# A change to a kernel

A Trainium2 kernel in raw Bass. Each change is traced through the code before it is run; then its result is given, and at the end why.

## The inputs

From the reference program:

~~~python
D_MODEL = 1024
BATCH = 1
SEQ = 256
DEPTH = 2
N_MIXERS = 2
N_RWKV_LAYERS = (DEPTH + 1) // 2
N_DSA_LAYERS = DEPTH // 2
N_META = 16
D_FF = 2816
NORM_EPS = 1e-6
HEAD_DIM = 64
ROPE_DIM = HEAD_DIM // 4
ROPE_THETA = 500000.0
RWKV_HEADS = D_MODEL // HEAD_DIM
D_DECAY_LORA = 64
D_AAA_LORA = 64
D_GATE_LORA = 160
RWKV_LN_EPS = 64e-5
ATT_HEADS = D_MODEL // HEAD_DIM
ATT_KV_HEADS = 4
ATT_GROUP = ATT_HEADS // ATT_KV_HEADS
IDX_HEADS = 8
IDX_DIM = 64
TOPK_MAX = 256
Q_BLOCK = 128
ATT_Q_W = ATT_HEADS * HEAD_DIM
ATT_KV_W = ATT_KV_HEADS * HEAD_DIM
IDX_Q_W = IDX_HEADS * IDX_DIM
ATT_SPLITS = (ATT_Q_W, ATT_Q_W + ATT_KV_W, ATT_Q_W + 2 * ATT_KV_W,
              ATT_Q_W + 2 * ATT_KV_W + IDX_Q_W, ATT_Q_W + 2 * ATT_KV_W + IDX_Q_W + IDX_DIM)
ATT_IN_W = ATT_Q_W + 2 * ATT_KV_W + IDX_Q_W + IDX_DIM + IDX_HEADS
DEPTH_2 = 1
HEAD_DIM_A = 64
N_HEADS_A = 8
WIDTH_A = N_HEADS_A * HEAD_DIM_A
DILATED_BRANCHES = ((128, 1), (512, 4), (2048, 16))
N_HEADS_B = 8
def setup_inputs(seed=0):
    out = dict(first_inputs(seed))
    for name, value in second_inputs(seed + 1).items():
        if name != "x":
            out[name + "_2"] = value
    return out
def setup_inputs(seed=0):
    import zlib
    import numpy as np
    out = dict(_drawn_inputs(seed))
    spreads = {}
    factors = {'rk_w1': 3.436,
     'rk_w2': 3.603,
     'rk_k_k': 3.227,
     'rk_lnx_g': 2.735,
     'at_q_g': 8.0,
     'at_k_g': 8.0,
     'norm_mix_g_2': 3.861,
     'qnorm_a_g_2': 8.0,
     'knorm_a_g_2': 7.873,
     'cq_norm_g_2': 8.0,
     'ckv_norm_g_2': 7.044,
     'qnorm_b_g_2': 8.0,
     'knorm_b_g_2': 8.0,
     'norm_ffn_g_2': 4.856}
    for name, (base, spread) in spreads.items():
        noise = np.random.default_rng([zlib.crc32(name.encode()), seed]).standard_normal(out[name].shape)
        drawn = base * np.exp(spread * noise) if base else spread * noise
        out[name] = __import__('jax').numpy.asarray(drawn.astype(out[name].dtype))
    for name, factor in factors.items():
        out[name] = (out[name] * factor).astype(out[name].dtype)
    return out
~~~

## The kernel

This version passes the check below. Parts that the changes do not touch are left out, as marked.

~~~python
import math
from contextlib import ExitStack, contextmanager
import numpy as np
import concourse.bass as bass
from concourse import mybir
F32 = mybir.dt.float32
F32R = mybir.dt.float32r
I32 = mybir.dt.int32
ALU = mybir.AluOpType
ACT = mybir.ActivationFunctionType
AX = mybir.AxisListType
D = 1024
KC = D // 128
META = 16
SEQ = 256
T = META + SEQ
FF = 2816
FC = FF // 128
# ... lines 19 to 29 left out
NEG = -1.0e30
CAP = 3.0e38
TAKEN = -3.4e38
STAGES = [
    ("f0_in", 22, 22, 2048), ("f0_dn", 16, 8, 1408),
    ("rk_k", 4, 4, 2048), ("lora_wa", 1, 1, 1024), ("rk_r", 4, 4, 2048), ("wa2", 1, 8, 1024),
    ("lora_g", 1, 1, 1280), ("rk_v", 4, 4, 2048),
    ("g2", 1, 4, 2048), ("rk_o", 4, 4, 2048),
    ("f1_in", 22, 22, 2048), ("f1_dn", 16, 8, 1408),
    ("f2_in", 22, 22, 2048), ("f2_dn", 16, 8, 1408),
    ("at_tail", 1, 1, 1024), ("at_qi", 2, 2, 2048), ("at_k", 1, 1, 2048), ("at_q", 4, 4, 2048),
# ... lines 41 to 47 stand in the diff
_u = _g = 0
for _name, _n, _m, _w in STAGES:
    U0[_name], G0[_name], UN[_name], GN[_name], UW[_name] = _u, _g, _n, _m, _w
    _u += _n
    _g += _m
UNITS = _u
RAW = 4
SPL = 2
def halves(w):
    cut = 1024 if w > 1024 else w // 2
    return (slice(0, cut), slice(cut, w))
# ... lines 59 to 71 left out
def shape_constants():
# ... lines 73 to 77 left out
    c["sel"] = np.zeros((128, 88), np.float32)
    c["sel"][np.arange(128), 30 + half] = 1.0
    for g, hd in enumerate(ROPE_ORDER):
        c["sel"][32 * g:32 * g + 32, 60 + hd] = 1.0
# ... lines 82 to 127 left out
    heads = np.repeat(np.arange(16), 64)
    rope = [4 * (g // 4) + ROPE_ORDER[g % 4] for g in np.repeat(np.arange(8), 32)]
    c["spread"] = (np.arange(16)[:, None] == np.concatenate([heads, rope])[None, :]).astype(np.float32)
# ... lines 131 to 143 left out
class Link:
# ... lines 145 to 157 left out
    def loop(self, times, per):
        first = self.n
        with self.eng.Fori(0, times) as i:
            self.i, self.per = i, per
            yield i
            assert self.n - first == per, f"steps {self.n - first}, not {per}"
# ... lines 164 to 178 left out
SPLITS = [("f0", 8), ("m0", 8), ("m1", 8), ("m2", 8), ("m3", 8), ("m4", 8), ("m5", 8), ("ro", 8),
          ("f1", 8), ("f2", 8), ("at", 8), ("f3", 8), ("b", 8), ("cq", 3), ("ckv", 1), ("ff", 8)]
X0, XM0 = {}, {}
_x = _m = 0
for _name, _n in SPLITS:
    X0[_name], XM0[_name] = _x, _m
    _x += _n
    _m += 0 if _name == "ro" else _n
NORMS = [(_name, 8) for _name in ("f0", "rk", "f1", "f2", "at", "f3", "b", "ff")]
# ... lines 188 to 192 left out
def build(nc, t):
    ctx = ExitStack()
    with ctx:
        used = [0]
        class Region:
            def __init__(self, start):
                self.here = start
            def __call__(self, name, shape, dtype=F32):
                size = 4 * int(np.prod(shape[1:]))
                x = nc.alloc_sbuf_tensor_at(name, shape, dtype, offset=self.here)
                self.here += (size + 31) // 32 * 32
                used[0] = max(used[0], self.here)
                return x
        def sem(name):
            return ctx.enter_context(nc.semaphore(name))
        keep = Region((nc.sbuf_base + 63) // 32 * 32)
        keep_at = keep.here
# ... lines 210 to 216 left out
        sel = keep("sel", [128, 88])
# ... lines 218 to 221 left out
        arena = keep.here
        xr = Region(arena)
# ... lines 224 to 226 left out
        after_x0 = xr.here
        xh[1] = xr("xh1", [128, KC, T], F32R)
        xl[1] = xr("xl1", [128, KC, T], F32R)
        after_x1 = xr.here
        ff = Region(after_x0)
        hid_h = ff("hid_h", [128, FC * T], F32R)
        hid_l = ff("hid_l", [128, FC * T], F32R)
        upg = ff("upg", [128, 2, T])
        sig = ff("sig", [128, 2, T])
        ff = Region(after_x0)
        hid2_h = ff("hid2_h", [128, 32 * SEQ], F32R)
        hid2_l = ff("hid2_l", [128, 32 * SEQ], F32R)
        act2 = ff("act2", [128, 2, 2, SEQ])
        hidf2 = ff("hidf2", [128, 2, 2, SEQ])
        outt = ff("outt", [128, KC, SEQ])
        rk = Region(after_x1)
        hn = rk("hn", [128, KC, T])
        xx = rk("xx", [128, KC, T])
        in_x2 = Region(rk.here)
        xh.append(in_x2("xh2", [128, KC, T], F32R))
        xl.append(in_x2("xl2", [128, KC, T], F32R))
        AR = Region(after_x0)("AR", [128, KC, NB, 2, BLK])
        after_ar = after_x0 + 4 * 2 * KC * TP
        r2 = Region(after_ar)
# ... lines 251 to 253 left out
        rk.here = gam_at = r2.here
        R_ = rk("R_", [128, KC, TP])
        A_ = rk("A_", [128, KC, TP])
        Gam = Region(gam_at)("Gam", [128, KC, NCH, HD])
        lh_at = rk.here
        lh = rk("lh", [128, T])
        lh_h = rk("lh_h", [128, T], F32R)
        lh_l = rk("lh_l", [128, T], F32R)
        gh = rk("gh", [80, 2, T])
        lh_end = rk.here
        gh_h = rk("gh_h", [128, 2, T], F32R)
        gh_l = rk("gh_l", [128, 2, T], F32R)
        wend = rk("wend", [128, KC, NCH])
        masks = rk("masks", [128, 7 * CH + 3 * BLK + HD])
        K_ = rk("K_", [128, KC, TP])
        bv_at = rk.here
        BV = rk("BV", [128, KC, 2, TP])
        B_, V_ = BV[:, :, 0, :], BV[:, :, 1, :]
        in_x3 = Region(bv_at)
        xh.append(in_x3("xh3", [128, KC, T], F32R))
        xl.append(in_x3("xl3", [128, KC, T], F32R))
        GG = Region(bv_at)("GG", [128, KC, NCH, HD])
        w_at = rk.here
        W_ = rk("W_", [128, KC, TP])
        bonus = Region(w_at)("bonus", [128, KC, T])
        early = Region(w_at)
# ... lines 280 to 282 left out
        assert w_at >= after_x0 + 4 * (2 * FC * T + 4 * T) and early.here <= rk.here
        in_x0 = Region(arena)
        in_x0("gn_squares", [128, KC, TP])
        kden = in_x0("kden", [128, T])
        knorm = Region(lh_at)("knorm", [128, T])
        at_top = Region(rk.here)
        wst = at_top("wst", [128, TP])
        lessk = at_top("lessk", [128, KC])
        tok4, kb, mrb, lt, uz, xt, xx3, lm, qq = [], [], [], [], [], [], [], [], []
        low_, mid, top, in_lh = Region(arena), Region(after_ar), Region(rk.here), Region(lh_at)
# ... lines 293 to 296 left out
        for p, (k_at, m_at, x_at, l_at) in enumerate(((low_,) * 4, (mid,) * 4, (mid,) * 4, (mid, in_lh, top, in_lh))):
            tok4.append(Region(four[p])(f"tok{p}", [BLK, 2, NB, 5, HD]))
            kb.append(k_at(f"kb{p}", [BLK, 2, NB, 2 * BLK]))
            mrb.append(m_at(f"mrb{p}", [BLK, 2, NB * BLK]))
            uz.append(Region(x_at.here)(f"uz{p}", [BLK, 2, NB, 2 * HD]))
# ... lines 302 to 307 left out
        in_low = Region(arena)
        S_ = [in_low(f"S{e}", [128, KC, HD]) for e in range(2)]
        assert low_.here <= after_x0 and mid.here <= gam_at and in_lh.here <= lh_end
        ds_ = Region(after_x1)
        rot_a = ds_("rot_a", [128, 128])
        cs_a = ds_("cs_a", [128, 2, T])
        cap = ds_("cap", [128, 2, T])
        qT = ds_("qT", [128, 8, SEQ])
        kT = ds_("kT", [128, 2, T])
        qiT = ds_("qiT", [128, 4, SEQ])
        kiT = ds_("kiT", [128, T])
        tailr = ds_("tailr", [128, T])
        vt = ds_("vt", [128, 3, 256])
        wit = ds_("wit", [128, 2, 8])
        rel = ds_("rel", [128, 2, 2, T])
        score = ds_("score", [128, 2, T])
        taken = [ds_(f"taken{i}", [128, 2, T]) for i in range(2)]
        m8 = ds_("m8", [128, 8])
        rcol_a = ds_("rcol_a", [128, 3, 4])
        sqk = ds_("sqk", [128, 2, T])
        sqq = ds_("sqq", [128, 8, SEQ])
        hinvk = ds_("hinvk", [128, T])
        hinvq = ds_("hinvq", [128, SEQ])
        rta = ds_("rta", [128, 2, T])
        lga = ds_("lga", [128, 2, 2, T])
        pra = ds_("pra", [128, 2, 2, T])
        prna = ds_("prna", [128, 2, 2, T])
        ptsa = ds_("ptsa", [128, 2, 2, 384])
        amin = ds_("amin", [128, 32])
        asuma = ds_("asuma", [128, 32])
        ainva = ds_("ainva", [128, 32])
        b2 = Region(after_x1)
        qka = b2("qka", [128, 8, SEQ])
        vat = b2("vat", [128, 2, 512])
        lath = b2("lath", [128, 8, SEQ], F32R)
        latl = b2("latl", [128, 8, SEQ], F32R)
        rings = b2.here
        craw = b2("craw", [128, 2, 2, SEQ])
        squares = Region(rings)("squares", [128, 8, SEQ])
        b2.here = rings + 4 * 8 * SEQ
        kr = b2("kr", [128, SEQ])
        kg = b2("kg", [128, SEQ])
        krs = b2("krs", [32, SEQ])
        lgb = Region(b2.here)("lgb", [128, 2, 2, SEQ])
        ksq = b2("ksq", [128, 4, SEQ])
        krot = b2("krot", [128, SEQ])
        qn = b2("qn", [128, 4, SEQ])
        qr = b2("qr", [128, 2, SEQ])
        qg = b2("qg", [128, 2, SEQ])
        kn = b2("kn", [128, 4, SEQ])
        krf = b2("krf", [128, 2, SEQ])
        vbt = b2("vbt", [128, 2, 512])
        hinva = b2("hinva", [16, SEQ])
        hinvb = b2("hinvb", [8, SEQ])
        prb = Region(b2.here)("prb", [128, 2, 2, SEQ])
        bt = [b2(f"bt{n}", [128, 2, SEQ]) for n in range(2)]
        cvr = b2("cvr", [128, SEQ])
        ccol = b2("ccol", [128, 2, 4])
        ccol2 = b2("ccol2", [128, 2, 4])
        fq = b2("fq", [128, 2, 8])
        fneg = b2("fneg", [128, 2, 8])
        gqk = b2("gqk", [128, 1])
        rcol_c = b2("rcol_c", [128, 2, 4])
        rcol_b = b2("rcol_b", [128, 2, 4])
        bmin = b2("bmin", [128, 32])
        bbias = b2("bbias", [128, 32])
        bsum = b2("bsum", [128, 32])
        binv = b2("binv", [128, 32])
        tb = Region(max(b2.here, after_x0 + 4 * (2 * FC * T + 12 * T)))
        bias = tb("bias", [128, 8, 256])
# ... lines 378 to 393 stand in the diff
            return sel[:, 30 - 2 * tile:30 - 2 * tile + rows]
        def row(r, rows, m):
            return ident[0:rows, r:r + 1].broadcast_to([rows, m])
        s_raw = [sem(f"raw_arrived{i}") for i in range(RAW)]
        s_hi = sem("hi_split")
        s_lo = sem("lo_split")
        s_unit = sem("unit_used")
        s_free = sem("group_drained")
        s_xm = sem("x_made")
        s_xh = sem("x_high")
        s_x = sem("x_low")
# ... lines 405 to 466 left out
        b_sqk, b_sqq, b_sumk, b_sumq = sem("k_squared"), sem("q_squared"), sem("k_summed"), sem("q_summed")
        b_qg, b_rotd, b_f, b_om = (sem("q_rope_gain"), sem("rope_added"), sem("query_factor"),
# ... lines 469 to 495 left out
        def _(sp):
# ... lines 497 to 502 left out
            def load(name):
                src, w, u0 = t["w_" + name], UW[name], U0[name]
                def body(us, i):
                    for u in us:
                        U = u0 + u
                        arrived, split = val(16 * (U // RAW), i, 16), val(2 * (U - RAW + 1), i, 8)
                        s = src[u] if i is None else src[bass.ds(i * 4 + u, 1)].rearrange("o p w -> (o p) w")
# ... lines 510 to 620 left out
        def _(pe):
# ... lines 622 to 637 left out
            def project(name, n, b, x, norm=None, straight=0, wide=False, between=None):
                def first_two():
# ... lines 640 to 642 left out
                    for k in range(KC):
                        pe.wait_ge(s_x, X0[x] + k + 1)
# ... lines 645 to 651 left out
                def body(us, i):
                    for u in us:
# ... lines 654 to 660 left out
                        for mi in range(2):
# ... lines 662 to 664 left out
                            for k in range(KC):
                                if x and u == 0 and mi == 0:
                                    pe.wait_ge(s_x, X0[x] + k + 1)
# ... lines 668 to 712 left out
            norm_sum("rk", T)
# ... lines 714 to 718 left out
            for mi, b in ((0, 2), (1, 0)):
                for k in range(KC):
                    pe.wait_ge(s_x, X0[f"m{1 + mi}"] + k + 1)
# ... lines 722 to 739 left out
            pe.wait_ge(s_x, X0["m5"] + KC)
            pe.wait_ge(s_kksq, 1)
            for c in range(KC):
                last = mm(PS[0:16, 4, 0:T], by_head(c), ktmp[:, c, 0:T], start=c == 0, stop=c == KC - 1)
# ... lines 744 to 747 left out
            for mi in range(2):
                for k in range(KC):
                    pe.wait_ge(s_x, X0["m4"] + k + 1)
# ... lines 751 to 982 left out
            for c in range(KC):
                pe.wait_ge(s_ysq, c + 1)
                last = mm(PS[0:16, 6, 0:T], by_head(c), A_[:, c, 0:T], start=c == 0, stop=c == KC - 1)
# ... lines 986 to 1012 left out
            for k in range(KC):
                if k in (0, 4):
                    pe.wait_ge(s_lo, 2 * U + k // 4 + 1)
                pe.wait_ge(s_x, X0["at"] + k + 1)
# ... lines 1017 to 1051 left out
            def query_sum(u):
                pe.wait_ge(s_hsq, u + 2)
                for t_ in (2 * u, 2 * u + 1):
                    last = mm(PS[0:16, 6, 0:SEQ], by_head(t_), sqq[:, t_, :], start=t_ == 0, stop=t_ == 7)
# ... lines 1056 to 1089 left out
            for t_ in range(2):
                last = mm(PS[0:4, 4, 0:T], by_head(t_, 4), sqk[:, t_, :], start=t_ == 0, stop=t_ == 1)
# ... lines 1092 to 1218 left out
            def b_pairs(name, u, norm=None):
                U, G = U0[name] + u, G0[name] + u
                for mi in range(2):
                    pe.wait_ge(s_lo, 2 * U + mi + 1)
                    if mi == 0:
                        pe.wait_ge(s_free, G - 1)
                    for k in range(KC):
                        if norm and mi == 0:
                            pe.wait_ge(s_x, X0["b"] + k + 1)
                        c = mi * 1024 + k * 128
                        last = products(PS[:, G % 2, mi * SEQ:mi * SEQ + SEQ], weights(U, ALLR, slice(c, c + 128)),
                                        (xh[0][:, k, 0:SEQ], xl[0][:, k, 0:SEQ]), k == 0, k == KC - 1)
                    last.then_inc(s_unit, 1)
# ... lines 1232 to 1238 stand in the diff
                for k in range(4 * q, 4 * q + 4):
                    for j in range(2):
                        tb_ = slice(j * 128, j * 128 + 128)
                        last = products(PS[:, G % 2, j * 256:j * 256 + 256], weights(U, ALLR, slice(k * 256, k * 256 + 256)),
                                        (xh[0][:, k, tb_], xl[0][:, k, tb_]), k == 0 and j == 0, k == KC - 1, tokens=True,
                                        skip_group_check=True)
                last.then_inc(s_unit, 1)
            def b_queries(u, q):
                U, G = U0["b_uq"] + u, G0["b_uq"] + u
                pe.wait_ge(s_lo, 2 * U + q + 1)
                if q == 0:
                    pe.wait_ge(s_free, G - 1)
                for k in range(4 * q, (4, 6)[q]):
                    for mi in range(2):
                        c = k * 256 + mi * 128
                        last = products(PS[:, G % 2, mi * SEQ:mi * SEQ + SEQ], weights(U, ALLR, slice(c, c + 128)),
                                        (lath[:, k, :], latl[:, k, :]), k == 0 and mi == 0, k == 5, skip_group_check=True)
                last.then_inc(s_unit, 1)
            def b_keys(g):
                U, G = U0["b_ukv"], G0["b_ukv"] + g
# ... lines 1259 to 1265 left out
            def b_latent_values(j):
                U, G = U0["b_ukv"], G0["b_ukv"] + 2 + j
                pe.wait_ge(s_free, G - 1)
                tb_ = slice(j * 128, j * 128 + 128)
                for k in range(2):
                    c = k * 1024 + 512
                    last = products(PS[:, G % 2, 0:512], weights(U, ALLR, slice(c, c + 512)),
                                    (lath[:, 6 + k, tb_], latl[:, 6 + k, tb_]), k == 0, k == 1, tokens=True)
# ... lines 1274 to 1288 left out
            def scores(J):
                p_, b = J % 8 // 2, J % 2
                nk = 128 * (b + 1)
                tb_ = slice(128 * b, 128 * b + 128)
                for e in range(2):
                    if J:
                        pe.wait_ge(s_lg, 2 * J - 1 + e)
                    r = slice(64 * e, 64 * e + 64)
                    if J < 8:
                        mm(PS[:, 4 + e, 0:nk], qka[r, p_, tb_], qka[r, 4 + p_, 0:nk], start=True, stop=True).then_inc(s_lgm, 1)
                    else:
                        mm(PS[:, 4 + e, 0:nk], qn[r, p_, tb_], kn[r, p_, 0:nk], start=True, stop=False)
                if J >= 8:
                    for e in range(2):
                        r = slice(64 * e + 32 * (p_ % 2), 64 * e + 32 * (p_ % 2) + 32)
                        mm(PS[:, 4 + e, 0:nk], qr[r, p_ // 2, tb_], krf[r, p_ // 2, 0:nk], start=False, stop=True).then_inc(s_lgm, 1)
            def transposes(J):
                pe.wait_ge(s_prn, 2 * J + 2)
                if J:
                    pe.wait_ge(s_pte, J)
                for e in range(2):
                    for n in range(J % 2 + 1):
                        last = nc.tensor.transpose(PS[:, 6, e * 256 + n * 128:e * 256 + n * 128 + 128],
                                                   prnb[:, J % 2, e, n * 128:n * 128 + 128], ident[:, :])
                last.then_inc(s_ptm, 1)
            def values(J):
                pe.wait_ge(s_pte, J + 1)
                if J:
                    pe.wait_ge(s_ol, J)
                p_, b, v_ = J % 8 // 2, J % 2, vat if J < 8 else vbt
                for n in range(b + 1):
                    for e in range(2):
                        g = 64 * (2 * p_ + e)
                        last = mm(PS[64 * e:64 * e + 64, 7, 0:128], v_[:, n, g:g + 64],
                                  ptb[:, J % 2, e, n * 128:n * 128 + 128], start=n == 0, stop=n == b)
                last.then_inc(s_om, 1)
            def attend(J):
                if J + 1 < 16:
                    scores(J + 1)
                if 0 <= J - 1 < 16:
# ... lines 1329 to 1334 stand in the diff
            U, G = U0["b_tail"], G0["b_tail"]
            pe.wait_ge(s_lo, 2 * U + 2)
            pe.wait_ge(s_free, G - 1)
            for k in range(KC):
                last = products(PS[:, G % 2, 0:SEQ], weights(U, ALLR, slice(k * 128, k * 128 + 128)),
                                (xh[0][:, k, 0:SEQ], xl[0][:, k, 0:SEQ]), k == 0, k == KC - 1)
            last.then_inc(s_unit, 2)
            for j in range(2):
                last = mm(PS[:, 7, 4 * j:4 * j + 4], rstd[:, j * 128:j * 128 + 128], ident[:, 0:4],
                          start=True, stop=True)
# ... lines 1345 to 1366 left out
            U = U0["b_ukv"]
            pe.wait_ge(s_lo, 2 * U + 2)
            pe.wait_ge(s_x, X0["ckv"] + 1)
            b_keys(0)
            b_keys(1)
            for j in range(8):
                if j % 2 == 0:
                    pe.wait_ge(s_hsq, AT5 + j // 2 + 1)
                last = mm(PS[0:16, 2, 0:SEQ], by_head(j), squares[:, j, :], start=j == 0, stop=j == 7)
# ... lines 1376 to 1378 left out
            pe.wait_ge(b_rotd, 1)
            pe.wait_ge(b_sqk, 1)
            mm(PS[0:8, 3, 0:SEQ], ones[0:32, 0:8], krs[:, :], start=True, stop=False)
            for j in range(4):
                if j % 2 == 0:
                    pe.wait_ge(b_sqk, 2 + j // 2)
                last = mm(PS[0:8, 3, 0:SEQ], by_head(j, 8), ksq[:, j, :], start=False, stop=j == 3)
            last.then_inc(b_sumk, 1)
            b_values(0, 0)
# ... lines 1388 to 1394 left out
            b_values(0, 1)
            pe.wait_ge(s_hinv, AT2 + 2)
            for q in range(2):
                last = mm(PS[:, 2, q * SEQ:q * SEQ + SEQ], spread_rope(q), hinvb[:, :], start=True, stop=True)
            last.then_inc(s_hb, 1)
            for n in range(2):
                if n:
                    pe.wait_ge(s_hsc, AT5 + 5)
                for q in range(2):
                    last = mm(PS[:, 3 - n, q * SEQ:q * SEQ + SEQ], spread_two(8, 2 * n + q), hinvb[:, :], start=True, stop=True)
# ... lines 1405 to 1445 stand in the diff
            attend(9)
            b_output(0, 0, (2,))
            b_output(0, 1, (2,))
            attend(10)
            attend(11)
            b_output(0, 0, (3,)).then_inc(s_unit, 1)
            b_output(0, 1, (3,)).then_inc(s_unit, 2)
            attend(12)
            attend(13)
            b_output(1, 0, (0,))
            b_output(1, 1, (0,))
            attend(14)
            attend(15)
            b_output(1, 0, (1,)).then_inc(s_unit, 1)
            b_output(1, 1, (1,))
            attend(16)
            values(15)
# ... lines 1463 to 1470 left out
            project("b_ff1", SEQ, 0, "ff", norm="ff", straight=4)
# ... lines 1472 to 1479 left out
        def _(dve):
# ... lines 1481 to 1524 left out
            def swiglu(f):
# ... lines 1526 to 1542 left out
                def third(u, i):
                    dve.wait_ge(s_hhi, val(hb + u + 1, i, 4))
                    o = slice(u * T, u * T + n) if i is None else bass.ds(i * (4 * T) + u * T, n)
# ... lines 1546 to 1561 left out
            def residual(name, n, w, units, factor, norm, g, split, last=False):
                per = 8 if w == 2 else 2
                def chunk(m, i):
                    return hv(n, m)[:, 0, :] if i is None else h[:, bass.ds(i * per + m, 1), T - n:T].rearrange("p o n -> p (o n)")
                def add(m, i):
# ... lines 1567 to 1588 left out
                    if m >= 2:
                        dve.wait_ge(s_x, val(X0[split] + m - 1, i, per))
                    gm = col(g + m) if i is None else vec[:, bass.ds(i * per + (g + m), 1)]
                    v.tensor_scalar(xg(m, n), x, gm, None, ALU.mult).then_inc(s_xm, 1)
                def after_act(m, i):
                    if g is not None:
                        dve.wait_ge(s_xh, val(X0[split] + m + 1, i, per))
                        o = slice(m, m + 1) if i is None else bass.ds(i * per + m, 1)
                        low(xl[0][:, o, 0:n].rearrange("p o n -> p (o n)"), xg(m, n),
                            xh[0][:, o, 0:n].rearrange("p o n -> p (o n)"), s_x)
# ... lines 1599 to 1608 left out
            def split_input(name, b, made, n, chunks=range(KC), at0=0):
                for k in chunks:
                    dve.wait_ge(s_xh, X0[name] + k - at0 + 1)
                    low(xl[b][:, k, 0:n], made(k), xh[b][:, k, 0:n], s_x)
# ... lines 1613 to 1640 left out
            for m in range(KC + 1):
                if m in (0, 4):
                    dve.wait_ge(s_h[m // 4], 16)
                if m < KC:
                    if m >= 2:
                        dve.wait_ge(s_x, m - 1)
                    v.tensor_scalar(xg(m, T), h[:, m, :], col(gain["f0"] + m), None, ALU.mult).then_inc(s_xm, 1)
                if m:
# ... lines 1649 to 1651 left out
                    low(xl[0][:, m - 1, :], xg(m - 1, T), xh[0][:, m - 1, :], s_x)
            swiglu("f0")
            residual("f0_dn", T, 1, 2, 0.5, "rk", None, None)
            dve.wait_ge(s_ssa, 8 * N0["rk"] + 8)
            rms("rk", T)
# ... lines 1657 to 1665 left out
            def mix(s, half):
# ... lines 1667 to 1671 left out
                for c in range(4 * half, 4 * half + 4):
                    n = X0[f"m{s}"] + c
                    if n >= X0["m0"] + 4:
                        dve.wait_ge(s_x, n - 3)
                    v.scalar_tensor_tensor(mixed_chunk(c), xx[:, c, :], col(VEC["rk_mix"] + 8 * which + c), hn[:, c, :],
                                           ALU.mult, ALU.add).then_inc(s_xm, 1)
                for c in range(4 * half, 4 * half + 4):
                    dve.wait_ge(s_xh, X0[f"m{s}"] + c + 1)
                    low(xl[b][:, c, :], mixed_chunk(c), xh[b][:, c, :], s_x)
# ... lines 1681 to 1947 left out
            norms, values = bank(G0["at_o"]), bank(G0["at_o"] + 1)
# ... lines 1949 to 1980 left out
            for j in range(19):
# ... lines 1982 to 1985 left out
                if 0 <= j - 3 < 16:
# ... lines 1987 to 1989 left out
                    low(xl[1][:, c // 2, o], PS[:, values + c % 2, 0:128], xh[1][:, c // 2, o], a_ol)
# ... lines 1991 to 2001 left out
            def latent_low(g):
                dve.wait_ge(s_xh, X0["cq"] + g + 1)
                low(latl[:, 2 * g:2 * g + 2, :], scaled_latent(g), lath[:, 2 * g:2 * g + 2, :], s_x)
            for u in range(4):
# ... lines 2006 to 2010 left out
                if u >= 2:
                    dve.wait_ge(s_xh, X0["cq"] + u - 1)
# ... lines 2013 to 2045 left out
            v.tensor_tensor(krot[:, :], krot[:, :], PS[:, 3, 0:SEQ], ALU.add).then_inc(b_rotd, 1)
            drain_normed("b_ka", 1, qka[:, 6:8, :])
            dve.wait_ge(s_cinv, 1)
            for g in range(2):
                dve.wait_ge(s_part, 11 + g)
                v.tensor_tensor(kn[:, 2 * g:2 * g + 2, :], chunk_pair(G0["b_ukv"] + g),
# ... lines 2052 to 2057 left out
            for j in range(2):
                G = G0["b_ukv"] + 2 + j
                dve.wait_ge(*((s_unit, 2 * (U0["b_ukv"] + 1)) if j else (s_part, 13)))
                v.tensor_scalar(vbt[:, j, :], PS[:, G % 2, 0:512], rcol_c[:, j, 0:1], None, ALU.mult).then_inc(s_free, 1)
            dve.wait_ge(s_hroot, AT2 + 1)
            v.reciprocal(hinva[:, :], hinva[:, :]).then_inc(s_hinv, 1)
            dve.wait_ge(b_sumk, 1)
            v.tensor_scalar(hinvb[:, :], PS[0:8, 3, 0:SEQ], 1 / 96, EPS, ALU.mult, ALU.add).then_inc(s_hvar, 1)
            dve.wait_ge(s_hroot, AT2 + 2)
            v.reciprocal(hinvb[:, :], hinvb[:, :]).then_inc(s_hinv, 1)
            def spread_pair(n):
                return PS[:, n, :].rearrange("p (q n) -> p q n", q=2)
            for n, (j, g) in enumerate(((0, "qa_g"), (4, "ka_g"), (2, "qa_g"), (6, "ka_g"))):
                dve.wait_ge(s_hb, AT5 + n + 1)
# ... lines 2072 to 2078 stand in the diff
                                          rcol_b[:, j, 0:1], None, ALU.mult)
                    ins.then_inc(s_free if j else s_dve, 1)
                step.n += 1
            values_drain(0)
            dve.wait_ge(s_hb, AT5 + 5)
            dve.wait_ge(b_rotd, 1)
            v.tensor_tensor(krf[:, :, :], krot[:, :].unsqueeze(1).broadcast_to([128, 2, SEQ]), spread_pair(2),
                            ALU.mult).then_inc(s_hsc, 1)
            for n in range(2):
                dve.wait_ge(s_hb, AT5 + 6 + n)
                x = kn[:, 2 * n:2 * n + 2, :]
# ... lines 2090 to 2106 left out
            def query_factor():
                dve.wait_ge(b_sumq, 1)
# ... lines 2109 to 2116 left out
            def probabilities(J):
# ... lines 2118 to 2120 left out
                if J >= 2:
                    dve.wait_ge(s_ptm, J - 1)
                for e in range(2):
                    c = 2 * J + e
                    v.tensor_scalar(prnb[:, J % 2, e, 0:nk], prb[:, J % 2, e, 0:nk], binv[:, c:c + 1], None,
                                    ALU.mult).then_inc(s_prn, 1)
            def queries_drain(u, dst):
                U, G = U0["b_uq"] + u, G0["b_uq"] + u
                dve.wait_ge(s_unit, 2 * (U + 1))
                v.tensor_copy(dst, chunk_pair(G)).then_inc(s_free, 1)
            dve.wait_ge(s_bld, 128)
# ... lines 2132 to 2143 stand in the diff
                    c = J - 3
# ... lines 2145 to 2166 stand in the diff
                def tail(u):
                    dve.wait_ge(s_hf2, val(u + 1, i, 4))
                    o = slice(2 * u * SEQ, 2 * u * SEQ + 2 * SEQ) if i is None else bass.ds(i * (8 * SEQ) + 2 * u * SEQ, 2 * SEQ)
                    low(hid2_l[:, o], hidf2[:, u % 2, :, :].rearrange("p m n -> p (m n)"), hid2_h[:, o], s_hlo2)
                for k, u in enumerate(us):
                    U, G = U0["b_ff1"] + u, G0["b_ff1"] + u
                    dve.wait_ge(s_unit, val(2 * (U + 1), i, 8))
                    if u == 0:
                        rms("ff", SEQ)
                    v.scalar_tensor_tensor(act2[:, u % 2, :, :], PS[:, bank(G):bank(G) + 2, 0:SEQ], 0.0,
                                           rstd[:, 0:SEQ].unsqueeze(1).broadcast_to([128, 2, SEQ]),
# ... lines 2178 to 2189 left out
        def _(act):
# ... lines 2191 to 2195 left out
            def hi(U, i=None, k=4, w=None, only=(0, 1)):
                if U >= UNITS:
                    return
                w = widths[U] if w is None else w
                act.wait_ge(s_raw[U % RAW], val(16 * (U // RAW + 1), i, 4 * k))
                for q, part in enumerate(halves(w)):
                    if q not in only:
                        continue
                    if U >= SPL:
                        act.wait_ge(s_unit, val(2 * (U - SPL) + q + 1, i, 2 * k))
                    f(whi[U % SPL][:, part], raw[U % RAW][:, part], ACT.Copy).then_inc(s_hi, 1)
# ... lines 2207 to 2216 left out
            def swiglu_in(fn):
                n, name, hb = tok[fn], fn + "_in", HB[fn]
                def high(u, i):
                    act.wait_ge(s_hid, val(hb + u + 1, i, 4))
                    o = slice(u * T, u * T + n) if i is None else bass.ds(i * (4 * T) + u * T, n)
# ... lines 2222 to 2236 left out
            def residual(name, n, w, units, norm, split, done=0):
                per = 4 if w == 2 else 2
                def after_add(j, i):
                    for m in range(j * w, j * w + w):
                        x = hv(n, m)[:, 0, :] if i is None else h[:, bass.ds(i * per + m, 1), T - n:T].rearrange("p o n -> p (o n)")
                        if split:
                            act.wait_ge(s_xm, val(XM0[split] + m + 1, i, per))
                            o = slice(m, m + 1) if i is None else bass.ds(i * per + m, 1)
# ... lines 2245 to 2268 left out
            for dst, name in ((ones, "ones"), (ident, "ident"), (bo64, "bo64"), (sel, "sel")):
# ... lines 2270 to 2286 left out
            residual("f0_dn", T, 1, 2, "rk", None)
            root("rk", T)
# ... lines 2289 to 2480 left out
            values = bank(G0["at_o"] + 1)
            for j in range(19):
# ... lines 2483 to 2489 left out
                if 0 <= j - 3 < 16:
                    c = j - 3
                    act.wait_ge(a_om, c + 1)
                    f(xh[1][:, c // 2, 128 * (c % 2):128 * (c % 2) + 128], PS[:, values + c % 2, 0:128],
# ... lines 2494 to 2509 left out
            def latent(g):
# ... lines 2511 to 2514 left out
                act.wait_ge(s_xm, XM0["cq"] + g + 1)
                f(lath[:, 2 * g:2 * g + 2, :], scaled_latent(g), ACT.Copy).then_inc(s_xh, 1)
            def heads_square(name, u, j):
                act.wait_ge(s_free, G0[name] + u + 1)
                f(squares[:, j:j + 2, :], qka[:, j:j + 2, :], ACT.Square).then_inc(s_hsq, 1)
# ... lines 2520 to 2536 left out
            act.wait_ge(s_cv, 1)
            f(cvr[:, :], cvr[:, :], ACT.Sqrt).then_inc(s_cst, 1)
            hi(U0["b_ka"] + 1)
            heads_square("b_qa", 1, 2)
            hi(U0["b_ukv"])
            heads_square("b_ka", 0, 4)
            hi(U0["b_va"])
            heads_square("b_ka", 1, 6)
            for g in range(2):
                act.wait_ge(s_free, G0["b_ukv"] + g + 1)
# ... lines 2547 to 2556 stand in the diff
            for J in range(19):
                if 0 <= J - 2 < 16:
                    c = J - 2
                    w = 128 * (c % 2 + 1)
                    act.wait_ge(s_ptm, c + 1)
                    if c >= 2:
                        act.wait_ge(s_om, c - 1)
                    f(ptb[:, c % 2, :, 0:w], PS[:, 6, :].rearrange("p (e x) -> p e x", e=2)[:, :, 0:w], ACT.Copy).then_inc(s_pte, 1)
                if 0 <= J - 3 < 16:
# ... lines 2566 to 2572 stand in the diff
                    nk = 128 * (J % 2 + 1)
                    for e in range(2):
                        c = 2 * J + e
                        if J < 8:
                            act.wait_ge(s_lg, c + 1)
                        else:
                            act.wait_ge(b_lb, J - 7)
                        if J >= 2:
                            act.wait_ge(s_prn, c - 3)
                        hd = 2 * (J % 8 // 2) + e
                        f(prb[:, J % 2, e, 0:nk], lgb[:, J % 2, e, 0:nk], ACT.Exp,
# ... lines 2584 to 2601 stand in the diff
                    hi(U0["b_o"] + 2, only=(1,))
                    hi(U0["b_o"] + 3)
            hi(U0["b_ff1"])
            residual("b_o", SEQ, 2, 1, "ff", "ff", done=4)
            def ff1(us, i):
                for u in us:
                    hi(U0["b_ff1"] + u + 1, i, 4, 2048)
                    if u == 0:
                        root("ff", SEQ)
                    act.wait_ge(s_free, val(G0["b_ff1"] + u + 1, i, 4))
                    step.do(f(hidf2[:, u % 2, :, :], act2[:, u % 2, :, :], ACT.Square))
                    o = slice(2 * u * SEQ, 2 * u * SEQ + 2 * SEQ) if i is None else bass.ds(i * (8 * SEQ) + 2 * u * SEQ, 2 * SEQ)
# ... lines 2614 to 2619 left out
def tiles(w, cols):
    k, n = w.shape[0] // 128, w.shape[1] // cols
    return np.ascontiguousarray(w.reshape(k, 128, n, cols).transpose(2, 1, 0, 3)).reshape(n, 128, k * cols)
def pairs(w):
    n = w.shape[1] // 256
    x = w.reshape(KC, 128, n, 2, 128).transpose(2, 1, 3, 0, 4)
    return np.ascontiguousarray(x).reshape(n, 128, 2048)
# ... lines 2627 to 2632 left out
def layout(inp):
# ... lines 2634 to 2637 left out
    for i in range(4):
        w = f["ffn_w_in"][i // 2, i % 2]
        w = w.reshape(D, 2, FC, 128).transpose(0, 2, 1, 3).reshape(D, 2 * FF)
        out[f"w_f{i}_in"] = pairs(w)
        out[f"w_f{i}_dn"] = down_units(f["ffn_w_out"][i // 2, i % 2], 2)
    for name in "rkvo":
        out["w_rk_" + name] = pairs(f["rk_w_" + name][0])
    out["w_lora_wa"] = tiles(np.concatenate([f["rk_w1"][0], f["rk_a1"][0]], 1), 128)
    out["w_lora_g"] = tiles(f["rk_g1"][0], 160)
    out["w_wa2"] = np.concatenate([f["rk_w2"][0], f["rk_a2"][0]], 0)[None]
    g2 = np.zeros((1, 128, 2, D), np.float32)
    g2[0, 0:80] = f["rk_g2"][0].reshape(2, 80, D).transpose(1, 0, 2)
    out["w_g2"] = g2.reshape(1, 128, 2 * D)
    w = f["at_w_in"][0]
    head = [8 * (j // 4) + 4 * e + j % 4 for j in range(8) for e in range(2)]
    by_pair = (64 * np.array(head)[:, None] + np.arange(64)[None, :]).reshape(-1)
    out["w_at_q"] = pairs(w[:, 0:1024][:, by_pair])
    out["w_at_k"] = pairs(w[:, 1024:1280])
    out["w_at_v"] = tiles(w[:, 1280:1536], 256)
    out["w_at_qi"] = pairs(w[:, 1536:2048])
    out["w_at_tail"] = tiles(np.concatenate([w[:, 2048:2120], np.zeros((D, 56), np.float32)], 1), 128)
# ... lines 2659 to 2665 stand in the diff
    rope = [4 * (j // 4) + ROPE_ORDER[j % 4] for j in range(8)]
    out["w_b_uq"] = tiles(np.concatenate([uq[:, rope, 64:96].reshape(768, 256), uq[:, :, 0:64].reshape(768, 512)], 1), 256)
    kv = f["w_ukv_2"].reshape(256, 8, 128)
    out["w_b_ukv"] = tiles(np.concatenate([kv[:, :, 0:64].reshape(256, 512), kv[:, :, 64:].reshape(256, 512)], 1), 1024)
    out["w_b_o"] = np.ascontiguousarray(f["w_o_2"].reshape(2, 4, 128, 2, 512).transpose(0, 3, 2, 1, 4)).reshape(4, 128, 2048)
    out["w_b_ff1"] = pairs(f["w_ff1_2"])
    out["w_b_ff2"] = down_units(f["w_ff2_2"], 2)
    vecs = [f["norm_g"], f["rk_mix"], f["rk_w0"], f["rk_a0"], f["rk_k_k"], f["rk_k_a"], f["rk_r_k"],
            f["rk_lnx_g"], f["rk_lnx_b"], f["norm_mix_g_2"], f["norm_ffn_g_2"], f["cq_norm_g_2"], f["ckv_norm_g_2"]]
    vecs += [np.concatenate([f[n].reshape(-1)] * 2) for n in ("at_q_g", "at_k_g", "qnorm_a_g_2", "knorm_a_g_2")]
    for n in ("qnorm_b_g_2", "knorm_b_g_2"):
# ... lines 2677 to 2699 left out
~~~

## The check

Each version is built for the chip and then run in the instruction-level simulator with its race detector on. The run must end, and the outputs must be finite and agree with the reference within bounds. A version can fail by a data race, a semaphore race, a deadlock, NaN or inf, wrong values, a read of memory that it has not written, or a refusal by the build. The simulator fills memory that was never written with NaN and refuses most reads of bytes that still belong to an earlier tile.

## Change 1, to the kernel above

~~~diff
--- before.py
+++ after.py
@@ -41,7 +41,7 @@
     ("at_v", 1, 1, 2048), ("at_o", 4, 4, 2048),
     ("f3_in", 22, 22, 2048), ("f3_dn", 16, 8, 1408),
     ("b_cq", 3, 3, 2048), ("b_ckv", 1, 1, 2048), ("b_tail", 1, 1, 1024), ("b_qa", 2, 2, 2048), ("b_ka", 2, 2, 2048),
-    ("b_ukv", 1, 4, 2048), ("b_va", 2, 2, 2048), ("b_uq", 3, 3, 1536),
+    ("b_ukv", 1, 4, 2048), ("b_va", 1, 1, 2048), ("b_uq", 3, 3, 1536), ("b_vb", 1, 1, 2048),
     ("b_o", 4, 4, 2048), ("b_ff1", 16, 16, 2048), ("b_ff2", 16, 8, 2048),
 ]
 U0, G0, UN, GN, UW = {}, {}, {}, {}, {}
@@ -378,16 +378,15 @@
         causal = tb("causal", [128, 256])
         rot_b = tb("rot_b", [128, 128])
         cs_b = tb("cs_b", [128, 2, SEQ])
+        posi_at = tb.here
         posi = tb("posi", [128, SEQ], I32)
         posf = tb("posf", [128, SEQ])
         ang = tb("ang", [128, SEQ])
         red = tb("red", [128, SEQ])
         freq = tb("freq", [128, 2])
         spread = tb("spread", [16, 1280])
-        an = Region(arena)
-        prnb = an("prnb", [128, 2, 2, SEQ])
-        ptb = an("ptb", [128, 2, 2, SEQ])
-        assert an.here <= after_x0
+        prnb = Region(posi_at)("prnb", [128, 2, 2, SEQ])
+        ptb = tb("ptb", [128, 2, 2, SEQ])
         assert used[0] <= nc.sbuf_usable_end, (used[0], nc.sbuf_usable_end)
         PS = ctx.enter_context(nc.psum_tensor("PS", [128, 8, 512], F32))
         def by_head(tile, rows=16):
@@ -1232,7 +1231,8 @@
                     if norm and mi == 0:
                         norm_sum(norm, SEQ)
             def b_values(u, q):
-                U, G = U0["b_va"] + u, G0["b_va"] + u
+                name = ("b_va", "b_vb")[u]
+                U, G = U0[name], G0[name]
                 pe.wait_ge(s_lo, 2 * U + q + 1)
                 if q == 0:
                     pe.wait_ge(s_free, G - 1)
@@ -1329,6 +1329,14 @@
                     transposes(J - 1)
                 if 0 <= J - 2 < 16:
                     values(J - 2)
+            def query_sums():
+                pe.wait_ge(b_sqq, 3)
+                for j in range(2):
+                    tb_ = slice(j * 128, j * 128 + 128)
+                    for q in range(6):
+                        heads = by_head(q - 2, 8) if q >= 2 else sel[:, 60 - 4 * q:68 - 4 * q]
+                        last = mm(PS[:, 3, 8 * j:8 * j + 8], squares[:, q, tb_], heads, start=q == 0, stop=q == 5)
+                last.then_inc(b_sumq, 1)
             for u in range(3):
                 b_pairs("b_cq", u, norm="b" if u == 0 else None)
             b_pairs("b_ckv", 0)
@@ -1405,41 +1413,36 @@
                 last.then_inc(s_hb, 1)
             pe.wait_ge(s_hsc, AT5 + 2)
             scores(0)
-            b_values(1, 0)
+            pe.wait_ge(s_x, X0["cq"] + 3)
+            b_queries(0, 0)
             attend(0)
-            b_values(1, 1)
+            b_queries(0, 1)
             pe.wait_ge(s_hsc, AT5 + 4)
             attend(1)
-            pe.wait_ge(s_x, X0["cq"] + 3)
-            b_queries(0, 0)
+            b_queries(1, 0)
             attend(2)
-            b_queries(0, 1)
-            attend(3)
-            b_queries(1, 0)
-            attend(4)
             b_queries(1, 1)
             pe.wait_ge(b_qg, 1)
             pe.wait_ge(s_hsc, AT5 + 7)
             for q in range(2):
                 last = mm(PS[:, 2, q * SEQ:q * SEQ + SEQ], rot_b[:, :], qg[:, q, :], start=True, stop=True)
             last.then_inc(s_hrot, 1)
+            attend(3)
+            b_queries(2, 0)
+            attend(4)
+            b_queries(2, 1)
             attend(5)
-            b_queries(2, 0)
-            attend(6)
-            b_queries(2, 1)
-            transposes(6)
-            values(5)
+            b_values(1, 0)
+            query_sums()
+            b_values(1, 1)
+            scores(7)
+            transposes(5)
+            pe.wait_ge(s_free, G0["b_vb"] + 1)
+            values(4)
+            pe.wait_ge(b_rotd, 2)
+            attend(7)
             pe.wait_ge(s_free, G0["b_o"])
             b_output(0, 0, (0, 1)).then_inc(s_unit, 1)
-            pe.wait_ge(b_sqq, 3)
-            for j in range(2):
-                tb_ = slice(j * 128, j * 128 + 128)
-                for q in range(6):
-                    heads = by_head(q - 2, 8) if q >= 2 else sel[:, 60 - 4 * q:68 - 4 * q]
-                    last = mm(PS[:, 3, 8 * j:8 * j + 8], squares[:, q, tb_], heads, start=q == 0, stop=q == 5)
-            last.then_inc(b_sumq, 1)
-            pe.wait_ge(b_rotd, 2)
-            scores(8)
             attend(8)
             pe.wait_ge(b_f, 1)
             b_output(0, 1, (0, 1))
@@ -2072,7 +2075,8 @@
                 x = qka[:, j:j + 2, :]
                 v.scalar_tensor_tensor(x, x, col(VEC[g]), spread_pair(4 + n), ALU.mult, ALU.mult).then_inc(s_hsc, 1)
             def values_drain(u):
-                U, G = U0["b_va"] + u, G0["b_va"] + u
+                name = ("b_va", "b_vb")[u]
+                U, G = U0[name], G0[name]
                 dve.wait_ge(s_unit, 2 * (U + 1))
                 for j in range(2):
                     ins = v.tensor_scalar(vat[:, j, u * 256:u * 256 + 256], PS[:, G % 2, j * 256:j * 256 + 256],
@@ -2132,12 +2136,10 @@
             for J in range(19):
                 if J < 16:
                     logits(J)
-                if J == 8:
+                if J == 7:
                     query_factor()
                 if 8 <= J < 16:
                     exponent_bias(J)
-                if J == 1:
-                    values_drain(1)
                 if 0 <= J - 1 < 16:
                     probabilities(J - 1)
                 if 0 <= J - 3 < 16:
@@ -2145,22 +2147,24 @@
                     dve.wait_ge(s_oh, c + 1)
                     o = slice(128 * (c % 2), 128 * (c % 2) + 128)
                     low(xl[1][:, c // 2, o], PS[:, 7, 0:128], xh[1][:, c // 2, o], s_ol)
-                if J == 3:
+                if J == 1:
                     G = G0["b_uq"]
                     dve.wait_ge(s_unit, 2 * (U0["b_uq"] + 1))
                     v.tensor_scalar(qg[:, :, :], chunk_pair(G), col(VEC["qb_r"]), None, ALU.mult).then_inc(b_qg, 1)
                     queries_drain(0, qr[:, :, :])
-                if J == 5:
+                if J == 3:
                     queries_drain(1, qn[:, 0:2, :])
-                if J == 6:
+                if J == 4:
                     cos, sin = (cs_b[:, n, :].unsqueeze(1).broadcast_to([128, 2, SEQ]) for n in range(2))
                     dve.wait_ge(s_hrot, AT5 + 2)
                     step.do(v.tensor_tensor(spread_pair(2), spread_pair(2), sin, ALU.mult))
                     dve.wait_ge(b_sqq, 1)
                     step(v.tensor_tensor(qr[:, :, :], qg[:, :, :], cos, ALU.mult))
                     v.tensor_tensor(qr[:, :, :], qr[:, :, :], spread_pair(2), ALU.add).then_inc(b_rotd, 1)
-                if J == 7:
+                if J == 5:
                     queries_drain(2, qn[:, 2:4, :])
+                if J == 6:
+                    values_drain(1)
             residual("b_o", SEQ, 2, 1, 1.0, "ff", VEC["norm_ffn"], "ff", last=True)
             def ff1(us, i):
                 us = list(us)
@@ -2547,10 +2551,10 @@
                 f(ksq[:, 2 * g:2 * g + 2, :], kn[:, 2 * g:2 * g + 2, :], ACT.Square).then_inc(b_sqk, 1)
             act.wait_ge(s_hvar, AT2 + 1)
             f(hinva[:, :], hinva[:, :], ACT.Sqrt).then_inc(s_hroot, 1)
-            hi(U0["b_va"] + 1)
+            hi(U0["b_uq"])
             act.wait_ge(s_hvar, AT2 + 2)
             f(hinvb[:, :], hinvb[:, :], ACT.Sqrt).then_inc(s_hroot, 1)
-            hi(U0["b_uq"])
+            hi(U0["b_uq"] + 1)
             def queries_square(u, dst, src):
                 act.wait_ge(s_free, G0["b_uq"] + u + 1)
                 f(dst, src, ACT.Square).then_inc(b_sqq, 1)
@@ -2566,7 +2570,7 @@
                     c = J - 3
                     act.wait_ge(s_om, c + 1)
                     f(xh[1][:, c // 2, 128 * (c % 2):128 * (c % 2) + 128], PS[:, 7, 0:128], ACT.Copy).then_inc(s_oh, 1)
-                if J == 8:
+                if J == 7:
                     act.wait_ge(s_hvar, AT2 + 3)
                     f(fq[:, :, :], fq[:, :, :], ACT.Sqrt).then_inc(s_hroot, 1)
                 if J < 16:
@@ -2584,18 +2588,19 @@
                           bias=bmin[:, c:c + 1] if J < 8 else bbias[:, c:c + 1],
                           scale=-1.0 if J < 8 else fneg[:, J % 2, hd:hd + 1], accum_out=bsum[:, c:c + 1]).then_inc(s_ex, 1)
                 if J == 1:
-                    hi(U0["b_uq"] + 1)
+                    hi(U0["b_uq"] + 2)
+                if J == 2:
+                    queries_square(0, squares[:, 0:2, :], qr[:, :, :])
                 if J == 3:
-                    hi(U0["b_uq"] + 2)
+                    hi(U0["b_vb"])
                 if J == 4:
-                    queries_square(0, squares[:, 0:2, :], qr[:, :, :])
+                    queries_square(1, squares[:, 2:4, :], qn[:, 0:2, :])
                 if J == 5:
                     hi(U0["b_o"])
                 if J == 6:
-                    queries_square(1, squares[:, 2:4, :], qn[:, 0:2, :])
+                    queries_square(2, squares[:, 4:6, :], qn[:, 2:4, :])
                 if J == 7:
                     hi(U0["b_o"] + 1)
-                    queries_square(2, squares[:, 4:6, :], qn[:, 2:4, :])
                 if J == 9:
                     hi(U0["b_o"] + 2, only=(0,))
                 if J == 12:
@@ -2659,7 +2664,8 @@
     out["w_at_o"] = pairs(f["at_w_o"][0][by_pair])
     w = f["w_in_2"]
     out["w_b_qa"], out["w_b_ka"] = pairs(w[:, 0:512]), pairs(w[:, 512:1024])
-    out["w_b_va"], out["w_b_cq"] = tiles(w[:, 1024:1536], 256), pairs(w[:, 1536:2304])
+    out["w_b_va"], out["w_b_vb"] = tiles(w[:, 1024:1280], 256), tiles(w[:, 1280:1536], 256)
+    out["w_b_cq"] = pairs(w[:, 1536:2304])
     out["w_b_ckv"] = pairs(w[:, 2304:2560])
     out["w_b_tail"] = tiles(np.concatenate([w[:, 2560:2592]] * 4, 1), 128)
     uq = f["w_uq_2"].reshape(768, 8, 96)
~~~

### Trace

1. The diff, hunk by hunk.
 - STAGES: `b_va` shrinks to one unit, `b_vb` (1 unit, 1 group) goes after `b_uq`. Unit and group numbers.
 - SBUF: `prnb` moves from `arena` to `posi_at`; `ptb` moves to the end of `tb`.
 - PE `b_values`: takes U and G by name.
 - PE `query_sums`: the old inline block as a function (bank 3, `b_sqq`, `b_sumq`).
 - PE order: queries move forward, `b_values(1)` goes after `attend(5)`, `attend(6)` is spelled out.
 - DVE `values_drain`: names. DVE loop: drains at J=1, 3, 5, rotation at 4, `values_drain(1)` at 6, `query_factor` at 7.
 - ACT: `hi` names, squares at J=2, 4, 6, the `fq` root at 7.
 - `layout`: `w_b_va`, `w_b_vb`.

2. Numbers. Summing STAGES gives U0: ukv 194, va 195, uq 196 to 198, vb 199, o 200. G0: ukv 172 to 175, va 176, uq 177 to 179, vb 180, o 181. Before, 196 was `b_va`+1 and 197 to 199 were `b_uq`; totals and the `b_o` indices do not move. `tiles(w[:, 1024:1280], 256)` gives (1, 128, 2048), and `b_vb` the same, matching width 2048. The SP load order and the declaration of tensors are left out, so whether `b_vb` is loaded through STAGES cannot be read.

3. Splits on ACT. In unit numbers the calls stay 196, 197, then 198 at J=1, 199 at J=3, 200 at J=5, 201 at J=7. They wait for `s_unit` up to 2(U-2)+2: 198 needs 394, 199 needs 396, 200 needs 398, 201 needs 400. PE reaches 394 after `attend(0)`, 396 after `attend(2)`, 398 after `attend(4)`, 400 after `attend(5)`. Each was reached at the same place or later before. The lo splits are left out; they see the same unit numbers, with `uq` cut 1024/512 to match `for k in range(4 * q, (4, 6)[q])`.

4. Groups and banks 0 and 1. `b_queries(0)`: G=177, bank 1, waits `s_free` 176, so 175 is drained. `b_queries(1)`: 178, bank 0, waits 177, so `b_va` is drained. `b_queries(2)`: 179, bank 1, waits 178, the J=1 drain. `b_values(1)`: 180, bank 0, waits 179, the J=3 drain. DVE raises `s_free` to 178, 179, 180, 181 at J=1, 3, 5, 6, in group order. Each bank is free before reuse.

5. Is latent data ready for the earlier `b_queries(0, 0)`? It follows `pe.wait_ge(s_x, X0["cq"] + 3)`. PE has already passed `pe.wait_ge(s_x, X0["ckv"] + 1)`, a larger value of the same counter, so this wait cannot stall.

6. Deadlock, first trips. DVE J=1 waits `s_unit` 394; PE needs only `scores(1)`, which waits `s_lg` 1 and 2 from `logits(0)`. ACT J=2 `queries_square(0)` waits `s_free` 178 from DVE J=1. `attend(2)` needs `s_prn` 4 (DVE J=2), `s_pte` 1 (ACT J=2). DVE J=3 needs 396 after `attend(2)`, and its `low` of c=0 needs `values(0)`, inside `attend(2)`. The rotation product waits `b_qg` (DVE J=1) and `s_hsc` AT5+7 (before the loop); DVE J=4 waits `s_hrot` and `b_sqq` 1, both before it. No cycle.

7. Middle trips. `attend(4)`: `s_prn` 8 (DVE J=4), `s_pte` 3 and 4 from ACT J=4 and 5, where `transposes(3)` needs only 3 and `values(2)` needs 3; `s_ol` 2 is DVE J=4. DVE J=5 then drains at 398. `attend(5)` needs `s_prn` 10, `s_pte` 4, `s_ol` 3: all J=5. `query_sums` waits `b_sqq` 3, from ACT J=6, whose waits are `s_ptm` 5 and `s_om` 4 (both from `attend(5)`), logits 6, `s_prn` 10 and `s_free` 180 (both DVE J=5). DVE J=6 waits 400, given by `b_values(1, 1)`, after `query_sums`; nothing ahead of it needs the drain. Does `values(4)` read `vat` columns 256 and up undrained? `pe.wait_ge(s_free, G0["b_vb"] + 1)` is 181, DVE J=6.

8. Last of the moved trips. `scores(7)` needs `s_lg` 13, 14 (`logits(6)`). `transposes(5)` needs `s_prn` 12 and `s_pte` 5, both at J=6. DVE J=7 runs `logits(7)`, then `query_factor`: `b_sumq` is already raised; ACT J=7 reaches the root after `s_ptm` 6 and `s_om` 5, given by `transposes(5)` and `values(4)`. `attend(7)` gives `scores(8)`, `transposes(6)`, `values(5)`; `attend(8)` gives 9, 7, 6. Indices run without gap or repeat.

9. Bank 3 and bank 2. `query_sums` lands between halves of an open group in bank 0. The Trainium skill's PSUM page says a `first_mm` clears only its own 2 KiB bank, so bank 0's sum survives. Inside bank 3, the j=1 start comes after the j=0 group is complete. Earlier reads of bank 3 closed with the wait on AT5+7. `b_output(0, 1, ...)` still follows `b_f`, and `s_free` 181 now follows the bank 2 reads at J=4 in DVE order, with `b_rotd` 2 waited too.

10. `squares` chunk 0 is written at J=2 rather than 4. Its old reader, the head sum on PE, precedes `b_queries(0, 1)`; the skill's TensorE page says matmuls complete in program order, and ACT's `s_free` 178 hangs on that unit. `qr` is squared before the rotation overwrites it: `dve.wait_ge(b_sqq, 1)`. `scores(8)` reads `qn[:, 0:2]` and `qr` after `b_rotd` 2.

11. Does late `b_values(1)` read `xh[0]` after something overwrote it? With the old placement at `arena`, `prnb` and `ptb` would have. They moved out, and the residual's rewrite of `xh[0]` comes after the attention. `posi`, `posf`, `ang`, `red` are 4 x 1024 = 4096 bytes, `prnb` is 2 x 2 x 256 x 4 = 4096: `freq` and `spread` stay clear. The angle builders are left out; their product `cs_b` is already read in the key rotation, before DVE's first `prnb` write. Whether `posf` has another late reader is not visible.

12. Space. `b2` ends 88864 bytes after `after_x0` (17408 + 71456), `ds_` 87264, so `tb` starts at 88864, above both and above `outt`, which ends at 81920. `tb` now takes 21024 + 4096 = 25120, ending at 113984. `rk`, whose `R_` must clear live `hn` and `xx` (34816), reaches at least about 99 KB plus `masks`, then `wst` and the `top` tiles. A peak near or over `tb`'s is likely, but CH, BLK and `keep` are left out, so the total cannot be formed.

13. `values_drain(1)` adds `step.n += 1` after the J=4 steps instead of before; the `s_dve` count follows DVE's order, so later waits still match.

14. Weighing. No wait found lacks its increment, and every bank and buffer reuse has an ordering line. The riskiest new access is `values(4)` on the late half of `vat`, closed by the wait on `G0["b_vb"] + 1`; next is `prnb` on the angle scratch, resting partly on left-out code, and the space of `ptb`. The forecast is that the version passes.

Verdict before the run: it passes the check (chance of passing: 86 in 100).

### Result

The version passed the check. It also gave the right result on a Trainium2 chip.

## Why change 1 passed

A near version read memory that it had not written, or went out of bounds:

~~~text
RuntimeError: Attempt to read data for sbuf tensor xh0_66 (id: 23) accessed memory that's potentially conflicting with
  - prnb_228 (line 202, 
~~~

From that version to this one:

~~~diff
--- before.py
+++ after.py
@@ -379,4 +379,5 @@
         rot_b = tb("rot_b", [128, 128])
         cs_b = tb("cs_b", [128, 2, SEQ])
+        posi_at = tb.here
         posi = tb("posi", [128, SEQ], I32)
         posf = tb("posf", [128, SEQ])
@@ -385,9 +386,6 @@
         freq = tb("freq", [128, 2])
         spread = tb("spread", [16, 1280])
-        an = Region(arena)
-        prnb = an("prnb", [128, 2, 2, SEQ])
-        ptb = an("ptb", [128, 2, 2, SEQ])
-        print("USED", used[0], "END", nc.sbuf_usable_end, "tb", tb.here, "b2", b2.here, "rk", rk.here, at_top.here, "ds", ds_.here, "ff", ff.here, "x0", after_x0, "arena", arena)
-        assert an.here <= after_x0
+        prnb = Region(posi_at)("prnb", [128, 2, 2, SEQ])
+        ptb = tb("ptb", [128, 2, 2, SEQ])
         assert used[0] <= nc.sbuf_usable_end, (used[0], nc.sbuf_usable_end)
         PS = ctx.enter_context(nc.psum_tensor("PS", [128, 8, 512], F32))
~~~

The riskiest consequence is the late read of `xh[0]`. `b_values(1, 0)` and `b_values(1, 1)` now run after `attend(5)` and multiply `xh[0][:, k, tb_]` and `xl[0][:, k, tb_]`. By then DVE has written `prnb` from `probabilities(0)` on, at its J=1.

Before the change, `prnb` and `ptb` could lie at `arena`. At J=1 DVE ran `values_drain(1)` ahead of `probabilities(J - 1)`, and its wait `dve.wait_ge(s_unit, 2 * (U + 1))` held the first `prnb` write until both halves of the product were done. ACT's `ptb` write waits on `s_ptm`, so it came later still. The change moves that drain to J=6, and this protection goes.

`prnb = Region(posi_at)(...)` and `ptb = tb(...)` keep it right. `prnb` fills the 4096 bytes of `posi`, `posf`, `ang` and `red`; `ptb` gets new bytes.

The near version still had `an = Region(arena)`. Its message names a read of `xh0_66` conflicting with `prnb_228`; the reader is likely `b_values(1, 0)`, since the instruction is not printed. The rule comes from the message: the simulator refuses most reads, under the old name, of bytes now held by another tensor. The near version has not been run on a chip; this version gave the right result there.

The trace in hindsight. The forecast was right. Step 11 decided it: it asked whether late `b_values(1)` reads an overwritten `xh[0]`, and closed that with the move out of `arena`. It did not name the older guard, `values_drain(1)` before `probabilities(0)`.

One slip: step 7 gives `attend(4)` "`s_pte` 3 and 4". `transposes(3)` waits for 3 and `values(2)` waits for 3, as the same sentence goes on to say; 4 is not needed. The unit and group numbers and 113984 recount correctly.

Step 12's "about 99 KB" for `rk` rests on left-out `TP` and `r2`; the result settles that the kernel fits. Step 11 left other readers of `posf` open and step 2 the `b_vb` load; the pass shows no fault from either.

To carry over. When a matmul is moved later past a buffer that shares bytes with its operand, check which wait held the buffer's first write behind that matmul, and whether the move takes that wait away; here new placement replaced it.
